# A change to a kernel

A Trainium2 kernel in Tile. Each change is traced through the code before it is run; then its result is given, and at the end why.

## The inputs

From the reference program:

~~~python
D_MODEL = 1024
BATCH = 1
SEQ = 1024
DEPTH = 1
N_MEM = 256
SB_HEADS = 8
SB_HEAD_DIM = 64
SB_WIDTH = SB_HEADS * SB_HEAD_DIM
ML_HEADS = 4
ML_HEAD_DIM = 128
ML_WIDTH = ML_HEADS * ML_HEAD_DIM
ML_CONV = 4
ML_CHUNK = 128
XA_HEADS = 4
XA_HEAD_DIM = 128
XA_WIDTH = XA_HEADS * XA_HEAD_DIM
N_BRANCH = 3
D_FF = 2816
FF_CONV = 3
Q_BLOCK = 128
EPS = 1e-6
IN_SIZES = (SB_WIDTH, SB_WIDTH, SB_WIDTH, ML_WIDTH, ML_WIDTH, ML_WIDTH, ML_WIDTH,
            ML_HEADS, ML_HEADS, XA_WIDTH, N_BRANCH * D_MODEL)
IN_TOTAL = sum(IN_SIZES)
kernel_name = 'stickbreak_mlstm_memxattn_convffn_hybrid'
_drawn_inputs = setup_inputs
def setup_inputs(seed: int = 0) -> dict:
    key = jax.random.key(seed)
    ks = jax.random.split(key, 24)
    def nrm(k, shape, scale):
        return jax.random.normal(k, shape, jnp.float32) * scale
    def gain(k, shape):
        return 1.0 + 0.02 * jax.random.normal(k, shape, jnp.float32)
    return {
        'x': nrm(ks[0], (BATCH, SEQ, D_MODEL), 1.0),
        'mem': nrm(ks[1], (BATCH, N_MEM, D_MODEL), 1.0),
        'g_mix': gain(ks[2], (DEPTH, D_MODEL)),
        'w_in': nrm(ks[3], (DEPTH, D_MODEL, IN_TOTAL), D_MODEL ** -0.5),
        'ml_conv_w': nrm(ks[4], (DEPTH, ML_CONV, 2 * ML_WIDTH), ML_CONV ** -0.5),
        'ml_conv_b': nrm(ks[5], (DEPTH, 2 * ML_WIDTH), 0.01),
        'ml_b_i': nrm(ks[6], (DEPTH, ML_HEADS), 0.1),
        'ml_b_f': jnp.linspace(3.0, 6.0, ML_HEADS, dtype=jnp.float32)[None, :] + nrm(ks[7], (DEPTH, ML_HEADS), 0.1),
        'ml_g_out': gain(ks[8], (DEPTH, ML_HEADS, ML_HEAD_DIM)),
        'g_mem': gain(ks[9], (DEPTH, D_MODEL)),
        'w_mem_kv': nrm(ks[10], (DEPTH, D_MODEL, 2 * XA_WIDTH), D_MODEL ** -0.5),
        'xa_g_q': gain(ks[11], (DEPTH, XA_HEAD_DIM)),
        'xa_g_k': gain(ks[12], (DEPTH, XA_HEAD_DIM)),
        'w_sb_out': nrm(ks[13], (DEPTH, SB_WIDTH, D_MODEL), SB_WIDTH ** -0.5),
        'w_ml_out': nrm(ks[14], (DEPTH, ML_WIDTH, D_MODEL), ML_WIDTH ** -0.5),
        'w_xa_out': nrm(ks[15], (DEPTH, XA_WIDTH, D_MODEL), XA_WIDTH ** -0.5),
        'w_o': nrm(ks[16], (DEPTH, D_MODEL, D_MODEL), D_MODEL ** -0.5),
        'g_ffn': gain(ks[17], (DEPTH, D_MODEL)),
        'w_up': nrm(ks[18], (DEPTH, D_MODEL, 2 * D_FF), D_MODEL ** -0.5),
        'ff_conv_w': nrm(ks[19], (DEPTH, FF_CONV, 2 * D_FF), FF_CONV ** -0.5),
        'ff_conv_b': nrm(ks[20], (DEPTH, 2 * D_FF), 0.01),
        'w_down': nrm(ks[21], (DEPTH, D_FF, D_MODEL), D_FF ** -0.5),
    }
def setup_inputs(seed=0):
    import zlib
    import numpy as np
    out = dict(_drawn_inputs(seed))
    spreads = {}
    factors = {'g_mix': 4.01,
     'ml_conv_b': 64.0,
     'ml_b_i': 200.0,
     'ml_g_out': 96.2,
     'g_mem': 8.0,
     'xa_g_q': 8.0,
     'xa_g_k': 8.0,
     'g_ffn': 13.711,
     'ff_conv_b': 27.327}
    for name, (base, spread) in spreads.items():
        noise = np.random.default_rng([zlib.crc32(name.encode()), seed]).standard_normal(out[name].shape)
        drawn = base * np.exp(spread * noise) if base else spread * noise
        out[name] = __import__('jax').numpy.asarray(drawn.astype(out[name].dtype))
    for name, factor in factors.items():
        out[name] = (out[name] * factor).astype(out[name].dtype)
    return out
~~~

## The kernel

This version passes the check below.

~~~python
import math
from contextlib import ExitStack
import concourse.bass as bass
import concourse.tile as tile
from concourse import mybir
from concourse.masks import make_identity
from concourse._compat import with_exitstack
F32 = mybir.dt.float32
F32R = mybir.dt.float32r
AF = mybir.ActivationFunctionType
ALU = mybir.AluOpType
AX = mybir.AxisListType
PSUM = bass.MemoryType.PSUM
DRAM = bass.MemoryType.DRAM
P = 128
D = 1024
S = 1024
HALF = 512
KT = D // P
NMEM = 256
SBH, SBD = 8, 64
MLH, MLD = 4, 128
XAH, XAD = 4, 128
DFF = 2816
NF = DFF // P
NCH = S // P
EPS = 1e-6
NG = 4
NEG = -1.0
C_GMIX, C_GMEM, C_GFFN, C_CW, C_CB, C_GOUT, C_GQ, C_GK, C_FW, C_FB, C_BI, C_BF, C_END = (
    0, 8, 16, 24, 56, 64, 68, 69, 70, 202, 246, 247, 248)
T_SBQ, T_SBK, T_MLQ, T_MLK, T_MLO, T_XAQ, T_GATE = 0, 4, 8, 12, 16, 20, 24
@with_exitstack
def tile_hybrid_layer(ctx: ExitStack, tc: tile.TileContext, xT, memT, vecs, w_t, w_n, w_kv, w_if,
                      w_br, w_o, w_up, w_dn, outT):
    nc = tc.nc
    const = ctx.enter_context(tc.tile_pool(name="const", bufs=1))
    sb = ctx.enter_context(tc.tile_pool(name="sb", bufs=1))
    mx = ExitStack()
    mlp = mx.enter_context(tc.tile_pool(name="mlp", bufs=1))
    ps = ctx.enter_context(tc.tile_pool(name="ps", bufs=2, space=PSUM))
    dr = ctx.enter_context(tc.tile_pool(name="dr", bufs=1, space=DRAM))
    uid = [0]
    def nm(s):
        uid[0] += 1
        return f"{s}_{uid[0]}"
    BUFS = {"h": 16, "pg": 16, "sf": 8, "raw": 2, "whi": 2, "wlo": 2, "hf": 6, "me": 2,
            "mw": 8, "sm": 22, "px": 2, "x2": 4}
    late = [None]
    def T(shape, tag, dt=F32, bufs=None):
        pool = {"mw": mlp, "mst": mlp, "ga": mlp, "gm": mlp,  "px": late[0]}.get(tag, sb)
        return pool.tile(shape, dt, tag=tag, name=nm(tag), bufs=bufs or BUFS[tag])
    def page(tag="pg", dt=F32):
        return T([P, S], tag, dt)
    def half(dt=F32):
        return T([P, HALF], "hf", dt)
    def sf(n=HALF):
        return T([P, n], "sf")
    def small(n, p=P):
        return T([p, n], "sm")
    def bank(tag):
        return ps.tile([P, HALF], F32, tag=tag, name=nm("ps_" + tag), bufs=2)
    def dtile(shape, name):
        return dr.tile(shape, F32, tag=name, name=name)
    def hs(h):
        return slice(h * HALF, (h + 1) * HALF)
    def ts(t):
        return slice(t * P, (t + 1) * P)
    ident = const.tile([P, P], F32, tag="ident", name="ident")
    make_identity(nc, ident)
    ones = const.tile([P, P], F32, tag="ones", name="ones")
    nc.vector.memset(ones, 1.0)
    ones_r = const.tile([P, 2], F32R, tag="ones_r", name="ones_r")
    nc.vector.tensor_copy(ones_r, ones[:, :2])
    nhalf = const.tile([P, 8], F32, tag="nhalf", name="nhalf")
    nc.vector.memset(nhalf, -0.5)
    vec = const.tile([P, C_END], F32, tag="vec", name="vec")
    def col(i, n=1):
        return vec[:, i:i + n]
    def split(src, hi, lo, eng=None):
        nc.scalar.activation(hi, src, AF.Copy)
        (eng or nc.vector).tensor_sub(lo, src, hi.bitcast(F32))
    def wsplit(src, tag=None, eng=None):
        raw = T([P, S], "raw")
        nc.sync.dma_start(raw, src)
        hi = T([P, S], tag or "whi", F32R)
        lo = T([P, S], tag or "wlo", F32R)
        split(raw, hi, lo, eng)
        return hi, lo
    def mm3(out, lh, ll, rh, rl, start, stop):
        nc.tensor.matmul(out, lh, rh, start=start, stop=False)
        nc.tensor.matmul(out, lh, rl, start=False, stop=False)
        nc.tensor.matmul(out, ll, rh, start=False, stop=stop)
    def rstd_cols(ps_cols, n, width):
        c = small(8)[:, :n]
        nc.vector.tensor_scalar(c, ps_cols, 1.0 / width, EPS, op0=ALU.mult, op1=ALU.add)
        r = small(8)[:, :n]
        nc.gpsimd.tensor_tensor(r, c, nhalf[:, :n], op=ALU.pow)
        return r
    def rstd_rows(acc, n):
        nt = n // P
        pc = bank("tr")
        for t in range(nt):
            nc.tensor.matmul(pc[:, t:t + 1], acc[:, ts(t)], ones[:, :1], start=True, stop=True)
        return spread(rstd_cols(pc[:, :nt], nt, D), nt)
    def spread(r, nt):
        n = nt * P
        dg = half()
        for t in range(nt):
            nc.vector.tensor_scalar(dg[:, ts(t)], ident, r[:, t:t + 1], None, op0=ALU.mult)
        pb = bank("tr")
        nc.tensor.matmul(pb[:, :n], ones, dg[:, :n], start=True, stop=True)
        return pb[:, :n]
    def norm_split(src, g, rows, hi, lo, eng=None):
        n = src.shape[-1]
        t = half()[:, :n]
        nc.vector.scalar_tensor_tensor(t, src, g, rows, op0=ALU.mult, op1=ALU.mult)
        split(t, hi, lo, eng)
    nc.sync.dma_start(vec, vecs)
    mraw = [page() for _ in range(2)]
    mh = [page(dt=F32R) for _ in range(2)]
    ml = [page(dt=F32R) for _ in range(2)]
    for i in range(2):
        nc.sync.dma_start(mraw[i].rearrange("p (k m) -> p k m", k=4),
                          memT[4 * i:4 * i + 4].rearrange("k p m -> p k m"))
        for k in range(4):
            c = slice(k * NMEM, (k + 1) * NMEM)
            g = col(C_GMEM + 4 * i + k)
            nc.scalar.activation(mh[i][:, c], mraw[i][:, c], AF.Copy, scale=g)
            nc.vector.scalar_tensor_tensor(ml[i][:, c], mraw[i][:, c], g, mh[i][:, c].bitcast(F32),
                                           op0=ALU.mult, op1=ALU.subtract)
    gqk = const.tile([P, 1], F32, tag="gqk", name="gqk")
    nc.vector.tensor_mul(gqk, col(C_GQ), col(C_GK))
    xkv_d = dtile([XAH, P, 2, NMEM], "xkv_d")
    def mem_stats():
        for i in range(2):
            nc.scalar.activation(mraw[i], mraw[i], AF.Square)
        a, b = mraw
        nc.vector.tensor_add(a, a, b)
        nc.vector.tensor_add(a[:, :512], a[:, :512], a[:, 512:])
        nc.vector.tensor_add(a[:, :256], a[:, :256], a[:, 256:512])
        pc = bank("tr")
        for t in range(2):
            nc.tensor.matmul(pc[:, t:t + 1], a[:, ts(t)], ones[:, :1], start=True, stop=True)
        return rstd_cols(pc[:, :2], 2, D)
    def mem_mm(which, tag):
        pm = [bank(tag) for _ in range(2)]
        for b in range(4):
            wh, wl = wsplit(w_kv[which, b])
            for m in range(2):
                for kk in range(2):
                    k = 2 * b + kk
                    c = slice((k % 4) * NMEM + m * P, (k % 4) * NMEM + (m + 1) * P)
                    mm3(pm[m], mh[k // 4][:, c], ml[k // 4][:, c], wh[:, hs(kk)], wl[:, hs(kk)],
                        k == 0, k == KT - 1)
        return pm
    def mem_keys(pm, rm):
        for m in range(2):
            ss = small(8)
            kn = half()
            for h in range(XAH):
                nc.scalar.activation(kn[:, ts(h)], pm[m][:, ts(h)], AF.Square, scale=rm[:, m:m + 1],
                                     accum_out=ss[:, h:h + 1])
            r = rstd_cols(ss[:, :XAH], XAH, XAD)
            for h in range(XAH):
                nc.vector.tensor_scalar(kn[:, ts(h)], pm[m][:, ts(h)], rm[:, m:m + 1], r[:, h:h + 1],
                                        op0=ALU.mult, op1=ALU.mult)
            pt = bank("tr")
            for h in range(XAH):
                nc.tensor.transpose(pt[:, ts(h)], kn[:, ts(h)], ident)
            kt = half()
            nc.vector.tensor_scalar(kt, pt, gqk, None, op0=ALU.mult)
            nc.sync.dma_start(xkv_d[:, :, 0, ts(m)].rearrange("h p m -> p h m"), kt.rearrange("p (h m) -> p h m", h=XAH))
    def mem_values(pm, rm):
        for m in range(2):
            v = half()
            nc.scalar.activation(v, pm[m], AF.Copy, scale=rm[:, m:m + 1])
            nc.sync.dma_start(xkv_d[:, :, 1, ts(m)].rearrange("h p v -> p h v"), v.rearrange("p (h v) -> p h v", h=XAH))
    hh = [page("h", F32R) for _ in range(KT)]
    hl = [page("h", F32R) for _ in range(KT)]
    def x_load(h):
        xr = []
        for i in range(4):
            t = page()
            nc.sync.dma_start(t.rearrange("p (k r) -> p k r", k=2),
                              xT[2 * i:2 * i + 2, :, hs(h)].rearrange("k p r -> p k r"))
            xr += [t[:, hs(0)], t[:, hs(1)]]
        return xr
    def x_norm(h, xr):
        a = None
        for k in range(KT):
            sq = sf()
            nc.scalar.activation(sq, xr[k], AF.Square)
            if a is None:
                a = sq
            else:
                nc.vector.tensor_add(a, a, sq)
        rows = rstd_rows(a, HALF)
        for k in range(KT):
            norm_split(xr[k], col(C_GMIX + k), rows, hh[k][:, hs(h)], hl[k][:, hs(h)],
                       nc.gpsimd if k % 2 else None)
    pk = mem_mm(0, "pj")
    xr = {1: x_load(1)}
    rm = mem_stats()
    x_norm(1, xr[1])
    pv = mem_mm(1, "z")
    xr[0] = x_load(0)
    mem_keys(pk, rm)
    x_norm(0, xr[0])
    mem_values(pv, rm)
    def proj(src, rh, rl, consume, halves=(1, 0), tag="pj"):
        wh, wl = wsplit(src)
        for h in halves:
            p = bank(tag() if callable(tag) else tag)
            for k in range(KT):
                mm3(p, wh[:, ts(k)], wl[:, ts(k)], rh[k][:, hs(h)], rl[k][:, hs(h)], k == 0, k == KT - 1)
            consume(h, p)
    def proj_in(i, consume):
        proj(w_t[i], hh, hl, consume)
    def proj_nat(which, consume):
        ws = [wsplit(w_n[which, b], None if b < 2 else "pg") for b in range(4)]
        for t in range(NCH - 1, -1, -1):
            p = bank("pj")
            for k in range(KT):
                wh, wl = ws[k // 2]
                mm3(p, hh[k][:, ts(t)], hl[k][:, ts(t)], wh[:, hs(k % 2)], wl[:, hs(k % 2)],
                    k == 0, k == KT - 1)
            consume(t, p)
    def sb_qk(p):
        qs = [page(dt=F32R) for _ in range(2)]
        ks = [page(dt=F32R) for _ in range(2)]
        kl = page(dt=F32R)
        A, B = slice(0, 64), slice(64, 128)
        def eq(h, b):
            c = hs(h)
            nc.scalar.activation(qs[0][A, c], b[A], AF.Copy)
            nc.scalar.activation(qs[1][B, c], b[B], AF.Copy)
            nc.vector.tensor_sub(qs[0][B, c], b[A], qs[0][A, c].bitcast(F32))
            nc.vector.tensor_sub(qs[1][A, c], b[B], qs[1][B, c].bitcast(F32))
        def ek(h, b):
            c = hs(h)
            nc.scalar.activation(ks[0][A, c], b[A], AF.Copy)
            nc.scalar.activation(ks[1][B, c], b[B], AF.Copy)
            nc.scalar.activation(ks[0][B, c], b[A], AF.Copy)
            nc.scalar.activation(ks[1][A, c], b[B], AF.Copy)
            nc.vector.tensor_sub(kl[A, c], b[A], ks[0][A, c].bitcast(F32))
            nc.vector.tensor_sub(kl[B, c], b[B], ks[1][B, c].bitcast(F32))
        proj_in(T_SBQ + p, eq)
        proj_in(T_SBK + p, ek)
        return qs, ks, kl
    y_d = [dtile([4, P, S], f"y{b}_d") for b in range(3)]
    def store_y(b, j, h, src_ps):
        t = T([P, HALF], "me")
        nc.scalar.activation(t, src_ps, AF.Copy)
        nc.sync.dma_start(y_d[b][j, :, hs(h)], t)
    def sb_attn(p, st):
        qs, ks, kl = st
        pv = None
        for rb in range(NCH - 1, -1, -1):
            nb = NCH - rb
            if rb % 4 == 3:
                pv = bank("pv")
            prev = [None, None]
            for o in range(0, nb, 4):
                m = min(4, nb - o)
                w = m * P
                c = slice((rb + o) * P, (rb + o) * P + w)
                wt = []
                for a in range(2):
                    q = slice(64 * a, 64 * a + 64)
                    g, f = sf(), sf(HALF + 1)
                    z = bank("z")
                    nc.tensor.matmul(z[:, :w], qs[a][:, ts(rb)], ks[a][:, c], start=True, stop=False)
                    nc.tensor.matmul(z[:, :w], qs[a][q, ts(rb)], kl[q, c], start=False, stop=True)
                    nc.scalar.activation(f[:, 1:w + 1], z[:, :w], AF.Sigmoid, scale=-0.125)
                    nc.scalar.activation(g[:, :w], z[:, :w], AF.Sigmoid, scale=0.125)
                    if o == 0:
                        nc.gpsimd.affine_select(out=f[:, 1:P + 1], in_=f[:, 1:P + 1], pattern=[[1, P]],
                                                compare_op=ALU.is_gt, fill=1.0, base=0, channel_multiplier=-1)
                        nc.gpsimd.affine_select(out=g[:, :P], in_=g[:, :P], pattern=[[1, P]],
                                                compare_op=ALU.is_gt, fill=0.0, base=0, channel_multiplier=-1)
                        nc.vector.memset(f[:, 0:1], 1.0)
                        init = 1.0
                    else:
                        nc.vector.tensor_copy(f[:, 0:1], prev[a])
                        init = f[:, 0:1]
                    nc.vector.tensor_tensor_scan(f[:, 1:w + 1], f[:, 1:w + 1], f[:, 1:w + 1], init,
                                                 op0=ALU.mult, op1=ALU.bypass)
                    nc.vector.tensor_mul(g[:, :w], g[:, :w], f[:, 0:w])
                    prev[a] = f[:, w:w + 1]
                    pt = bank("tr")
                    for j in range(m):
                        nc.tensor.transpose(pt[:, ts(j)], g[:, ts(j)], ident)
                    t = T([P, HALF], ("me", "hf")[a])
                    nc.scalar.activation(t[:, :w], pt[:, :w], AF.Copy)
                    wt.append(t)
                for j in range(m):
                    s = rb + o + j
                    for a in range(2):
                        nc.tensor.matmul(
                            pv[64 * a:64 * a + 64, ts(rb % 4)],
                            sbv[s // 2][:, s % 2, (2 * p + a) * 64:(2 * p + a + 1) * 64],
                            wt[a][:, ts(j)], start=(o + j == 0), stop=(o + j == nb - 1))
            if rb % 4 == 0:
                store_y(0, p, rb // 4, pv)
    st = sb_qk(0)
    sbv = [T([P, 2, HALF], "pg") for _ in range(4)]
    def ev_sbv(t, p):
        nc.scalar.activation(sbv[t // 2][:, t % 2, :], p, AF.Copy)
    proj_nat(0, ev_sbv)
    wraw = T([P, KT, 8], "hf")
    nc.sync.dma_start(wraw, w_if.rearrange("p (k n) -> p k n", n=8))
    wif = T([P, KT, P], "pg", F32R)
    nc.vector.memset(wif.bitcast(F32), 0.0)
    for g in range(2):
        src = wraw[:, :, 4 * g:4 * g + 4]
        hi = wif[:, :, 32 * g:32 * g + 4]
        nc.scalar.activation(hi, src, AF.Copy)
        nc.vector.tensor_sub(wif[:, :, 64 + 32 * g:68 + 32 * g], src, hi.bitcast(F32))
    if_d = dtile([2, MLH, S], "if_d")
    for h in (1, 0):
        p = bank("pj")
        for k in range(KT):
            nc.tensor.matmul(p[:100], wif[:, k, :100], hh[k][:, hs(h)], start=(k == 0), stop=False)
            nc.tensor.matmul(p[:100], wif[:, k, :100], hl[k][:, hs(h)], start=False, stop=(k == KT - 1))
        for g in range(2):
            a, b = half(), half()
            nc.scalar.activation(a[:MLH], p[64 + 32 * g:68 + 32 * g], AF.Copy)
            nc.vector.scalar_tensor_tensor(b[:MLH], p[32 * g:32 * g + 4], vec[:MLH, C_BI + g:C_BI + g + 1],
                                           a[:MLH], op0=ALU.add, op1=ALU.add)
            nc.sync.dma_start(if_d[g, :, hs(h)], b[:MLH])
    R = NCH * MLH
    def rows_tile():
        return T([R, P], "mw")
    gi, gf = rows_tile(), rows_tile()
    for g, t in ((0, gi), (1, gf)):
        nc.sync.dma_start(t, if_d[g].rearrange("h (c t) -> c h t", t=P))
    e = rows_tile()
    nc.scalar.activation(e, gf, AF.Abs)
    nc.scalar.activation(e, e, AF.Exp, scale=-1.0)
    u = rows_tile()
    nc.vector.tensor_scalar(u, e, 1.0, None, op0=ALU.add)
    lu = rows_tile()
    nc.scalar.activation(lu, u, AF.Ln)
    nc.vector.scalar_tensor_tensor(e, u, 1.0, e, op0=ALU.subtract, op1=ALU.subtract)
    nc.vector.reciprocal(u, u)
    nc.vector.tensor_mul(e, e, u)
    nc.vector.tensor_sub(lu, lu, e)
    bcur = rows_tile()
    nc.vector.scalar_tensor_tensor(bcur, gf, 0.0, lu, op0=ALU.min, op1=ALU.subtract)
    def suffix(cur, op):
        s = 1
        while s < P:
            nxt = rows_tile()
            nc.vector.tensor_tensor(nxt[:, :P - s], cur[:, :P - s], cur[:, s:], op=op)
            nc.vector.tensor_copy(nxt[:, P - s:], cur[:, P - s:])
            cur = nxt
            s *= 2
        return cur
    bcum = suffix(bcur, ALU.add)
    ga = T([R, P], "ga", bufs=1)
    nc.vector.tensor_sub(ga, gi, bcum)
    amax = suffix(ga, ALU.max)
    bl_d = dtile([2, R], "bl_d")
    nc.sync.dma_start(bl_d[0].rearrange("(r o) -> r o", o=1), bcum[:, 0:1])
    nc.sync.dma_start(bl_d[1].rearrange("(r o) -> r o", o=1), amax[:, 0:1])
    last = small(16, MLH)
    for g in range(2):
        nc.sync.dma_start(last[:, 8 * g:8 * g + 8].rearrange("h (c o) -> h c o", o=1),
                          bl_d[g].rearrange("(c h o) -> h c o", h=MLH, o=1))
    mp = small(8, MLH)
    nc.vector.memset(mp, 0.0)
    for c in range(NCH - 1, 0, -1):
        nc.vector.tensor_scalar(mp[:, c - 1:c], mp[:, c:c + 1], last[:, 8 + c:9 + c], last[:, c:c + 1],
                                op0=ALU.max, op1=ALU.add)
    mp_d = dtile([NCH, MLH], "mp_d")
    nc.sync.dma_start(mp_d.rearrange("c (h o) -> h c o", o=1), mp.rearrange("h (c o) -> h c o", o=1))
    mprev = small(1, R)
    nc.sync.dma_start(mprev, mp_d.rearrange("c (h o) -> (c h) o", o=1))
    gm = T([R, P], "gm", bufs=1)
    nc.vector.tensor_scalar(gm, amax, mprev, -1.0, op0=ALU.max, op1=ALU.mult)
    ge = rows_tile()
    nc.scalar.activation(ge, gm, AF.Exp, bias=mprev)
    gw = rows_tile()
    nc.scalar.activation(gw, ga, AF.Exp, bias=gm[:, 0:1])
    gfl = rows_tile()
    nc.vector.tensor_sub(gfl, gm, bcum)
    nc.scalar.activation(gfl, gfl, AF.Exp)
    me_d = dtile([2, R, P], "me_d")
    nc.sync.dma_start(me_d[0], gm)
    nc.sync.dma_start(me_d[1], ge)
    pt = bank("tr")
    for i, t in enumerate((ga, gw, gfl)):
        nc.tensor.transpose(pt[:, i * R:(i + 1) * R], t, ident[:R, :R])
    cols = const.tile([P, 3, R], F32, tag="cols", name="cols")
    nc.vector.tensor_copy(cols.rearrange("p a r -> p (a r)"), pt[:, :3 * R])
    for p in range(4):
        sb_attn(p, st)
        if p < 3:
            st = sb_qk(p + 1)
    v_d = dtile([NCH, P, HALF], "v_d")
    def ev_v(t, p):
        v = half()
        nc.scalar.activation(v, p, AF.Copy)
        nc.sync.dma_start(v_d[t], v)
    proj_nat(1, ev_v)
    gate_d = dtile([3 * KT, P, S], "gate_d")
    def gate_out(i, h, src, dst):
        nc.scalar.activation(dst, src, AF.Tanh, scale=0.5)
        nc.sync.dma_start(gate_d[i, :, hs(h)], dst)
    for i in range(NG):
        proj_in(T_GATE + i, lambda h, p, i=i: gate_out(i, h, p, half()))
    cyc = [0, 0]
    BANKS = ["pj", "z", "tr", "pv"]
    def any_bank():
        cyc[1] += 1
        return bank(BANKS[cyc[1] % len(BANKS)])
    def pair(tag):
        t = T([P, 2, HALF], tag, F32R)
        return t[:, 0], t[:, 1]
    def quarter(tag):
        return [pair(tag) for _ in range(4)]
    def qring(src):
        cyc[0] += 1
        t = pair(("whi", "wlo")[cyc[0] % 2])
        split(src, *t)
        return t
    def prod(a, b):
        p = any_bank()
        for k in range(4):
            mm3(p, a[0][:, ts(k)], a[1][:, ts(k)], *b[k], k == 0, k == 3)
        return p
    def pool_op(out, x, y, op):
        nc.gpsimd.tensor_tensor(out, x, y, op=op)
    def seven(tag, w1, w2, x, consume, early=False):
        raw = []
        for w in (w1, w2):
            if tag == "x2":
                raw += [T([P, HALF], tag) for _ in range(2)]
                for i in range(2):
                    nc.sync.dma_start(raw[i - 2], w[:, hs(i)])
            else:
                r = T([P, S], tag)
                nc.sync.dma_start(r, w)
                raw += [r[:, hs(0)], r[:, hs(1)]]
        a1, b1, a2, b2 = raw
        p1 = prod(qring(a1), x["au"])
        e1, c11 = sf()[:, :HALF], sf()[:, :HALF]
        nc.scalar.activation(e1, p1, AF.Copy)
        p2 = prod(qring(b1), x["bu"])
        nc.vector.tensor_add(c11, e1, p2)
        if early:
            s1, s2 = half(), half()
        else:
            sA = T([P, 2, HALF], "pg")
            s1, s2 = sA[:, 0], sA[:, 1]
        pool_op(s1, a2, b2, ALU.add)
        pool_op(s2, s1, a1, ALU.subtract)
        yield
        p5 = prod(qring(s1), x["t1"])
        p6 = prod(qring(s2), x["t2"])
        consume(0, 1, c11)
        u4, c22 = sf()[:, :HALF], sf()[:, :HALF]
        nc.vector.tensor_add(e1, e1, p6)
        nc.vector.tensor_add(u4, e1, p5)
        yield
        sB = T([P, 2, HALF], "pg")
        s3, s4 = sB[:, 0], sB[:, 1]
        pool_op(s3, a1, a2, ALU.subtract)
        p7 = prod(qring(s3), x["t3"])
        nc.vector.tensor_add(e1, e1, p7)
        nc.vector.tensor_add(c22, u4, p7)
        pool_op(s4, b1, s2, ALU.subtract)
        p3 = prod(qring(s4), x["bl"])
        nc.vector.tensor_add(u4, u4, p3)
        consume(0, 0, u4)
        p4 = prod(qring(b2), x["t4"])
        nc.vector.tensor_add(e1, e1, p4)
        consume(1, 1, e1)
        consume(1, 0, c22)
        yield
    RAWS = ["raw", "pg"]
    def halves_of(k0, h):
        return [(hh[k][:, hs(h)], hl[k][:, hs(h)]) for k in range(k0, k0 + 4)]
    gx = {"au": halves_of(0, 1), "bu": halves_of(4, 1), "bl": halves_of(4, 0), "t3": halves_of(0, 0)}
    for n in ("t1", "t2", "t4"):
        gx[n] = quarter("pg")
    def f32(ap):
        return ap.bitcast(F32)
    for k in range(4):
        au, bu, bl, al = (gx[n][k] for n in ("au", "bu", "bl", "t3"))
        t, w = sf()[:, :HALF], sf()[:, :HALF]
        nc.vector.tensor_sub(t, f32(al[0]), f32(au[0]))
        pool_op(w, f32(al[1]), f32(au[1]), ALU.subtract)
        nc.vector.tensor_add(t, t, w)
        split(t, *gx["t1"][k])
        nc.vector.tensor_sub(t, f32(bl[0]), t)
        nc.vector.tensor_add(t, t, f32(bl[1]))
        split(t, *gx["t2"][k])
        nc.vector.tensor_sub(w, f32(bu[0]), t)
        nc.vector.tensor_add(w, w, f32(bu[1]))
        split(w, *gx["t4"][k])
        nc.vector.tensor_sub(t, t, f32(au[0]))
        nc.vector.tensor_sub(t, t, f32(au[1]))
        split(t, *al)
    un = [0]
    def unit(i, j, consume):
        for _ in seven(RAWS[un[0] % 2], w_t[i], w_t[j], gx, consume):
            pass
        un[0] += 1
    gn = [NG]
    def gate_unit():
        i = gn[0]
        gn[0] += 2
        unit(T_GATE + i, T_GATE + i + 1, lambda j, h, c: gate_out(i + j, h, c, c))
    KAP = (0.5, 0.5 / math.sqrt(MLD))
    cw = const.tile([P, 40], F32, tag="cw", name="cw")
    for g in range(2):
        for a, b, n in ((0, C_CW, 16), (32, C_CB, 4)):
            nc.vector.tensor_scalar(cw[:, a + g * n:a + (g + 1) * n], col(b + g * n, n), KAP[g], None,
                                    op0=ALU.mult)
    def conv(h, p, taps, bias, out, halo):
        n = len(taps)
        nc.scalar.activation(out, p, AF.Identity, bias=bias, scale=taps[0])
        for s in range(1, n):
            nc.vector.scalar_tensor_tensor(out[:, :HALF - s], p[:, s:], taps[s], out[:, :HALF - s],
                                           op0=ALU.mult, op1=ALU.add)
        if h == 1:
            nc.vector.tensor_copy(halo[:, :n - 1], p[:, :n - 1])
        else:
            for s in range(1, n):
                nc.vector.scalar_tensor_tensor(out[:, HALF - s:], halo[:, :s], taps[s], out[:, HALF - s:],
                                               op0=ALU.mult, op1=ALU.add)
    qk_d = dtile([2 * MLH, P, S], "qk_d")
    o_d = dtile([MLH, P, S], "o_d")
    def ml_qk(i):
        halo = [small(4), small(4)]
        def ev(g, h, p):
            j = 4 * g + i
            taps = [cw[:, 4 * j + 3 - s:4 * j + 4 - s] for s in range(4)]
            y, th = half(), half()
            conv(h, p, taps, cw[:, 32 + j:33 + j], y, halo[g])
            nc.scalar.activation(th, y, AF.Tanh, scale=0.5 / KAP[g])
            nc.vector.scalar_tensor_tensor(y, th, 1.0, y, op0=ALU.add, op1=ALU.mult)
            nc.sync.dma_start(qk_d[j, :, hs(h)], y)
        unit(T_MLQ + i, T_MLK + i, ev)
    def ml_o(j):
        def ev(g, h, p):
            nc.scalar.activation(p, p, AF.Tanh, scale=0.5)
            nc.vector.tensor_scalar(p, p, 1.0, 0.5, op0=ALU.add, op1=ALU.mult)
            nc.sync.dma_start(o_d[j + g, :, hs(h)], p)
        unit(T_MLO + j, T_MLO + j + 1, ev)
    def ml_chunk(g, c, state):
        hd = (2 * g, 2 * g + 1)
        qk = T([P, 2, 2, P], "x2")
        for i in range(2):
            nc.sync.dma_start(qk[:, i], qk_d[4 * i + 2 * g:4 * i + 2 * g + 2, :, ts(c)].rearrange("h p t -> p h t"))
        q, k = qk[:, 0], qk[:, 1]
        vx = T([P, 2, 129], "hf")
        nc.gpsimd.memset(vx[:, :, 128:129], 1.0)
        nc.sync.dma_start(vx[:, :, :P], v_d[c, :, 256 * g:256 * g + 256].rearrange("p (h v) -> p h v", h=2))
        og = T([P, 2, P], "mw")
        nc.sync.dma_start(og, o_d[2 * g:2 * g + 2, :, ts(c)].rearrange("h p t -> p h t"))
        me = T([P, 2, 2, P], "me")
        for i in range(2):
            nc.sync.dma_start(me[:, i].rearrange("p h t -> p (h t)"),
                              me_d[i, 4 * c + 2 * g:4 * c + 2 * g + 2].rearrange("h t -> (h t)")
                              .partition_broadcast(P))
        nc.gpsimd.affine_select(out=me[:, 0], in_=me[:, 0], pattern=[[0, 2], [-1, P]], compare_op=ALU.is_ge,
                                fill=-1e30, base=0, channel_multiplier=1)
        dt_ = T([P, 2, P], "mw")
        qt = T([P, 2, P], "mw")
        for i, h in enumerate(hd):
            r = 4 * c + h
            nc.scalar.activation(dt_[:, i], me[:, 0, i], AF.Exp, bias=cols[:, 0, r:r + 1])
            nc.gpsimd.tensor_mul(qt[:, i], q[:, i], me[:, 1, i])
        pz = bank("z")
        for i in range(2):
            nc.tensor.matmul(pz[:, ts(i)], k[:, i], q[:, i], start=True, stop=True)
        nc.vector.tensor_mul(dt_.rearrange("p h t -> p (h t)"), dt_.rearrange("p h t -> p (h t)"), pz[:, :2 * P])
        pn = bank("pv")
        first = state[0] is None
        for i, h in enumerate(hd):
            o_ = pn[:, i * 129:(i + 1) * 129]
            if not first:
                nc.tensor.matmul(o_, qt[:, i], state[0][:, i], start=True, stop=False)
            nc.tensor.matmul(o_, dt_[:, i], vx[:, i], start=first, stop=True)
        if c > 0:
            kw = T([P, 2, P], "mw")
            pk = bank("tr")
            for i, h in enumerate(hd):
                nc.tensor.transpose(pk[:, ts(i)], k[:, i], ident)
            for i, h in enumerate(hd):
                r = 4 * c + h
                nc.vector.tensor_scalar(kw[:, i], pk[:, ts(i)], cols[:, 1, r:r + 1], None, op0=ALU.mult)
            pst = bank("z")
            for i, h in enumerate(hd):
                nc.tensor.matmul(pst[:, i * 129:(i + 1) * 129], kw[:, i], vx[:, i], start=True, stop=True)
            new = T([P, 2, 129], "mst", bufs=2) if first else state[0]
            for i in range(2):
                s_ = pst[:, i * 129:(i + 1) * 129]
                if first:
                    nc.vector.tensor_copy(new[:, i], s_)
                else:
                    nc.vector.scalar_tensor_tensor(new[:, i], new[:, i], me[:, 1, i, 0:1], s_,
                                                   op0=ALU.mult, op1=ALU.add)
            state[0] = new
        pn2 = pn[:, :258].rearrange("p (h v) -> p h v", h=2)
        rd = small(2)
        r0 = 4 * c + 2 * g
        nc.vector.scalar_tensor_tensor(rd, pn2[:, :, 128], -1.0, cols[:, 2, r0:r0 + 2],
                                       op0=ALU.mult, op1=ALU.max)
        nc.vector.tensor_tensor(rd, rd, pn2[:, :, 128], op=ALU.max)
        nc.vector.reciprocal(rd, rd)
        ss = small(2)
        yn = T([P, 2, P], "mw")
        for i in range(2):
            nc.scalar.activation(yn[:, i], pn2[:, i, :P], AF.Square, scale=rd[:, i:i + 1],
                                 accum_out=ss[:, i:i + 1])
        rr = rstd_cols(ss, 2, MLD)
        for i in range(2):
            nc.vector.tensor_scalar(yn[:, i], pn2[:, i, :P], rd[:, i:i + 1], rr[:, i:i + 1],
                                    op0=ALU.mult, op1=ALU.mult)
        py = bank("tr")
        for i in range(2):
            nc.tensor.transpose(py[:, ts(i)], yn[:, i], ident)
        for i, h in enumerate(hd):
            nc.vector.scalar_tensor_tensor(og[:, i], py[:, ts(i)], col(C_GOUT + h), og[:, i], op0=ALU.mult, op1=ALU.mult)
        nc.sync.dma_start(y_d[1][2 * g:2 * g + 2, :, ts(c)].rearrange("h p t -> p h t"), og)
    for i in range(4):
        ml_qk(i)
        gate_unit()
    for i in (0, 2):
        ml_o(i)
    state = [[None], [None]]
    for c in range(NCH - 1, -1, -1):
        for g in range(2):
            ml_chunk(g, c, state[g])
    xq_d = dtile([XAH, P, S], "xq_d")
    def xa_q(h0):
        def ev(g, h, p):
            sq = half()
            nc.scalar.activation(sq, p, AF.Square)
            pc = bank("tr")
            nc.tensor.matmul(pc, ones, sq, start=True, stop=True)
            nc.vector.tensor_scalar(sq, pc, 1.0 / XAD, EPS, op0=ALU.mult, op1=ALU.add)
            nc.gpsimd.tensor_tensor(sq, sq, nhalf[:, :1].to_broadcast([P, HALF]), op=ALU.pow)
            nc.vector.scalar_tensor_tensor(p, p, 1.0 / math.sqrt(XAD), sq, op0=ALU.mult, op1=ALU.mult)
            nc.sync.dma_start(xq_d[h0 + g, :, hs(h)], p)
        unit(T_XAQ + h0, T_XAQ + h0 + 1, ev)
    def xa_attn(h):
        kv = T([P, 2, NMEM], "x2")
        nc.sync.dma_start(kv, xkv_d[h])
        for hf in (1, 0):
            q = half()
            nc.sync.dma_start(q, xq_d[h, :, hs(hf)])
            pts = [bank("tr") for _ in range(2)]
            for t2 in range(2):
                z = bank("z")
                for i in range(2):
                    nc.tensor.matmul(z[:, i * NMEM:(i + 1) * NMEM], q[:, ts(2 * t2 + i)], kv[:, 0],
                                     start=True, stop=True)
                mx, sm = small(2), small(2)
                nc.vector.reduce_max(mx, z.rearrange("p (t m) -> p t m", t=2), axis=AX.X)
                nc.vector.tensor_scalar(mx, mx, -1.0, None, op0=ALU.mult)
                pr = sf()
                for i in range(2):
                    c = slice(i * NMEM, (i + 1) * NMEM)
                    nc.scalar.activation(pr[:, c], z[:, c], AF.Exp, bias=mx[:, i:i + 1], accum_out=sm[:, i:i + 1])
                nc.vector.reciprocal(sm, sm)
                for i in range(2):
                    c = slice(i * NMEM, (i + 1) * NMEM)
                    nc.vector.tensor_scalar(pr[:, c], pr[:, c], sm[:, i:i + 1], None, op0=ALU.mult)
                for i in range(2):
                    for m in range(2):
                        nc.tensor.transpose(pts[m][:, ts(2 * t2 + i)],
                                            pr[:, i * NMEM + m * P:i * NMEM + (m + 1) * P], ident)
            pv = bank("pv")
            for m in range(2):
                pT = sf()
                nc.scalar.activation(pT, pts[m], AF.Copy)
                nc.tensor.matmul(pv, kv[:, 1, ts(m)], pT, start=(m == 0), stop=(m == 1))
            store_y(2, h, hf, pv)
    for h in (0, 2):
        xa_q(h)
    for h in range(XAH):
        xa_attn(h)
    for _ in range((3 * KT - gn[0]) // 2):
        gate_unit()
    mx.close()
    late[0] = ctx.enter_context(tc.tile_pool(name="late", bufs=1))
    merged = [page() for _ in range(KT)]
    def get_gate(i):
        th = {}
        for h in (1, 0):
            th[h] = half()
            nc.sync.dma_start(th[h], gate_d[i, :, hs(h)])
        return th
    ths = {i: get_gate(i) for i in range(2)}
    ys = None
    for i in range(3 * KT):
        b, n = i // KT, i % KT
        if n == 0:
            ys = [wsplit(y_d[b][j], "h" if b else "pg") for j in range(4)]
        if n % 2 == 0:
            wh, wl = wsplit(w_br[b, n // 2])
        th = ths.pop(i)
        for h in (1, 0):
            p = bank("pj")
            for j in range(4):
                c = slice(((n % 2) * 4 + j) * P, ((n % 2) * 4 + j + 1) * P)
                mm3(p, wh[:, c], wl[:, c], ys[j][0][:, hs(h)], ys[j][1][:, hs(h)], j == 0, j == 3)
            dst = merged[n][:, hs(h)]
            if b == 0:
                nc.vector.scalar_tensor_tensor(dst, th[h], 1.0, p, op0=ALU.add, op1=ALU.mult)
            else:
                nc.vector.scalar_tensor_tensor(th[h], th[h], 1.0, p, op0=ALU.add, op1=ALU.mult)
                nc.vector.tensor_add(dst, dst, th[h])
        if i + 2 < 3 * KT:
            ths[i + 2] = get_gate(i + 2)
    m_hi = [page("pg", F32R) for _ in range(KT)]
    m_lo = [page("h", F32R) for _ in range(KT)]
    for h in (1, 0):
        for n in range(KT):
            split(merged[n][:, hs(h)], m_hi[n][:, hs(h)], m_lo[n][:, hs(h)])
    x1_d = dtile([KT, P, S], "x1_d")
    full = {1: [page() for _ in range(4)]}
    def fullk(h, k):
        return full[h][k // 2][:, hs(k % 2)]
    def h2_full(h, rows, x1s, k):
        nc.vector.scalar_tensor_tensor(fullk(h, k), x1s[k], col(C_GFFN + k), rows, op0=ALU.mult, op1=ALU.mult)
    def h2_upper(rows, x1s, k):
        h2_full(1, rows, x1s, k)
        split(fullk(1, k), *(bau, bbu)[k // 4][k % 4])
    bau, bbu = quarter("pg"), quarter("h")
    for h in (1, 0):
        x1s = []
        acc = half()
        def ev(d):
            def f(h, p):
                xr = half()
                nc.sync.dma_start(xr, xT[d, :, hs(h)])
                x1 = T([P, HALF], "x2") if h == 0 and d < 4 else sf()[:, :HALF]
                nc.vector.scalar_tensor_tensor(x1, p, 0.5, xr, op0=ALU.mult, op1=ALU.add)
                nc.sync.dma_start(x1_d[d, :, hs(h)], x1)
                x1s.append(x1)
                if d == 0:
                    nc.scalar.activation(acc, x1, AF.Square)
                else:
                    nc.scalar.activation(xr, x1, AF.Square)
                    nc.vector.tensor_add(acc, acc, xr)
            return f
        for d in range(KT):
            proj(w_o[d], m_hi, m_lo, ev(d), halves=(h,))
            if h == 0 and d > 0:
                if d == 1:
                    rows = rstd_rows(kept[0], HALF)
                for k in range(KT * (d - 1) // 7, KT * d // 7):
                    h2_upper(rows, kept[1], k)
        kept = (acc, x1s)
    act_d = dtile([NF, P, S], "act_d")
    RAWS[1:] = ("px", "x2")
    def ffn_up(f):
        ys = {}
        halo = [small(4), small(4)]
        def ev(g, h, p):
            i = g * NF + f
            taps = [col(C_FW + 3 * i + 2 - s) for s in range(3)]
            y = half() if g == 0 else T([P, HALF], "me")
            conv(h, p, taps, col(C_FB + i), y, halo[g])
            if g == 0:
                ys[h] = y
            else:
                nc.scalar.activation(y, y, AF.Silu)
                pool_op(ys[h], y, ys[h], ALU.mult)
                nc.sync.dma_start(act_d[f, :, hs(h)], ys[h])
        return seven(RAWS[f % 3], w_up[f], w_up[NF + f], fx, ev, f < 2)
    fx = {}
    NE = 3
    rows = rstd_rows(kept[0], HALF)
    up = [ffn_up(f) for f in range(NF)]
    full[0] = [page("h") for _ in range(4)]
    t1, t2 = quarter("h"), quarter("h")
    bbl, t3 = quarter("pg"), quarter("pg")
    fx.update(au=bau, bu=bbu, bl=bbl, t1=t1, t2=t2, t3=t3)
    for u in up[:NE]:
        next(u)
    for k in range(4):
        h2_full(0, rows, kept[1], k)
        nc.vector.tensor_sub(fullk(1, k), fullk(0, k), fullk(1, k))
        split(fullk(1, k), *t1[k])
    for k in range(4):
        h2_full(0, rows, kept[1], 4 + k)
        nc.vector.tensor_sub(fullk(1, k), fullk(0, 4 + k), fullk(1, k))
        split(fullk(1, k), *t2[k])
    next(up[0])
    for k in range(4):
        nc.vector.tensor_sub(fullk(1, 4 + k), fullk(1, 4 + k), fullk(1, k))
    next(up[1])
    for k in range(4):
        nc.vector.tensor_sub(fullk(0, k), fullk(0, 4 + k), fullk(0, k))
        split(fullk(0, k), *t3[k])
    for k in range(4):
        split(fullk(0, 4 + k), *bbl[k])
    next(up[2])
    t4 = fx["t4"] = quarter("h")
    for k in range(4):
        split(fullk(1, 4 + k), *t4[k])
    for i, u in enumerate(up):
        for _ in u:
            pass
    held = {}
    def act_pair(f2):
        if f2 not in held:
            out = []
            for f in (2 * f2, 2 * f2 + 1):
                raw = T([P, S], "px")
                nc.sync.dma_start(raw, act_d[f])
                tag = "h" if f < 8 else "pg"
                hi, lo = page(tag, F32R), page(tag, F32R)
                split(raw, hi, lo)
                out.append((hi, lo))
            if f2 < 7 or f2 == 10:
                held[f2] = out
            return out
        return held[f2]
    for dh in range(2):
        pb = [bank(t) for _ in range(2) for t in ("pj", "z", "tr", "pv")]
        order = list(range(11)) if dh == 0 else [10, 0, 7, 1, 8, 2, 9, 3, 4, 5, 6]
        def down(f2, wt, ac, d, h):
            for ff in range(2):
                c = slice(ff * HALF + d * P, ff * HALF + (d + 1) * P)
                mm3(pb[2 * d + h], wt[0][:, c], wt[1][:, c], ac[ff][0][:, hs(h)], ac[ff][1][:, hs(h)],
                    f2 == order[0] and ff == 0, f2 == order[-1] and ff == 1)
        for i in range(0, len(order) - 2):
            f2 = order[i]
            wt, ac = wsplit(w_dn[dh, f2]), act_pair(f2)
            for d in range(4):
                for h in range(2):
                    down(f2, wt, ac, d, h)
        end = [(f2, wsplit(w_dn[dh, f2]), act_pair(f2)) for f2 in order[-2:]]
        for d in range(4):
            for h in range(2):
                for f2, wt, ac in end:
                    down(f2, wt, ac, d, h)
                dd = 4 * dh + d
                t = half()
                nc.sync.dma_start(t, x1_d[dd, :, hs(h)])
                nc.vector.tensor_add(t, t, pb[2 * d + h])
                nc.sync.dma_start(outT[dd, :, hs(h)], t)
def _lay_out(inp):
    import numpy as np
    f = {k: np.asarray(v) for k, v in inp.items()}
    def tiles(w):
        n = w.shape[1] // P
        return w.reshape(KT, P, n, P).transpose(2, 1, 0, 3).reshape(n, P, KT * P)
    def wide(w):
        return w.reshape(4, 2, P, HALF).transpose(0, 2, 1, 3).reshape(4, P, 2 * HALF)
    def cols(v):
        return v.reshape(-1, P).T
    a = {}
    a["xT"] = f["x"][0][::-1].T.reshape(KT, P, S)
    a["memT"] = f["mem"][0].T.reshape(KT, P, NMEM)
    w = f["w_in"][0]
    o = [0]
    for n in (512, 512, 512, 512, 512, 512, 512, 4, 4, 512, 3072):
        o.append(o[-1] + n)
    sbq, sbk, sbv, mlq, mlk, mlv, mlo, mli, mlf, xaq, gate = (w[:, o[i]:o[i + 1]] for i in range(11))
    a["w_t"] = np.concatenate([tiles(t) for t in (sbq, sbk, mlq, mlk, mlo, xaq, gate)])
    a["w_n"] = np.stack([wide(sbv), wide(mlv)])
    kv = f["w_mem_kv"][0]
    a["w_kv"] = np.stack([wide(kv[:, :512]), wide(kv[:, 512:])])
    a["w_if"] = np.concatenate([mli, mlf], axis=1).reshape(KT, P, 8).transpose(1, 0, 2).reshape(P, KT * 8)
    a["w_br"] = np.stack([
        f[n][0].reshape(4, P, 4, 2, P).transpose(2, 1, 3, 0, 4).reshape(4, P, S)
        for n in ("w_sb_out", "w_ml_out", "w_xa_out")])
    a["w_o"] = tiles(f["w_o"][0])
    a["w_up"] = tiles(f["w_up"][0])
    a["w_dn"] = f["w_down"][0].reshape(NF // 2, 2, P, 2, HALF).transpose(3, 0, 2, 1, 4).reshape(2, NF // 2, P, S)
    z = np.zeros((P, C_END), np.float32)
    z[:, C_GMIX:C_GMIX + 8] = cols(f["g_mix"][0])
    z[:, C_GMEM:C_GMEM + 8] = cols(f["g_mem"][0])
    z[:, C_GFFN:C_GFFN + 8] = cols(f["g_ffn"][0])
    z[:, C_CW:C_CW + 32] = f["ml_conv_w"][0].T.reshape(8, P, 4).transpose(1, 0, 2).reshape(P, 32)
    z[:, C_CB:C_CB + 8] = cols(f["ml_conv_b"][0])
    z[:, C_GOUT:C_GOUT + 4] = f["ml_g_out"][0].T
    z[:, C_GQ] = f["xa_g_q"][0]
    z[:, C_GK] = f["xa_g_k"][0]
    z[:, C_FW:C_FW + 132] = f["ff_conv_w"][0].T.reshape(44, P, 3).transpose(1, 0, 2).reshape(P, 132)
    z[:, C_FB:C_FB + 44] = cols(f["ff_conv_b"][0])
    z[:MLH, C_BI] = f["ml_b_i"][0]
    z[:MLH, C_BF] = f["ml_b_f"][0]
    a["vecs"] = z
    return {k: np.ascontiguousarray(v) for k, v in a.items()}
_ARGS = ("xT", "memT", "vecs", "w_t", "w_n", "w_kv", "w_if", "w_br", "w_o", "w_up", "w_dn")
def kernel(**inputs):
    import numpy as np
    import concourse.bacc as bacc
    from concourse.bass_utils import run_bass_kernel_spmd
    nc = bacc.Bacc("TRN2", target_bir_lowering=False, num_devices=1)
    laid = _lay_out(inputs)
    arrays, args = {}, []
    for name in _ARGS:
        v = laid[name]
        arrays[f"in_{name}_dram"] = v
        args.append(nc.dram_tensor(f"in_{name}_dram", v.shape, mybir.dt.from_np(v.dtype), kind="ExternalInput").ap())
    args.append(nc.dram_tensor("out_0_dram", (KT, P, S), F32, kind="ExternalOutput").ap())
    with tile.TileContext(nc) as tc:
        tile_hybrid_layer(tc, *args)
    r = run_bass_kernel_spmd(nc, [arrays], core_ids=[0])
    o = r.results[0]["out_0_dram"].reshape(D, S)
    return np.ascontiguousarray(o.T[::-1])[None]
~~~

## The check

Each version is built for the chip and then run in the instruction-level simulator with its race detector on. The run must end, and the outputs must be finite and agree with the reference within bounds. A version can fail by a data race, a semaphore race, a deadlock, NaN or inf, wrong values, a read of memory that it has not written, or a refusal by the build. The simulator fills memory that was never written with NaN and refuses most reads of bytes that still belong to an earlier tile. Tile gives a tile its slot at its first write; tiles of one tag take their slots in the order in which the code first writes them, while other ready work may be reordered; a deadlock over slots is found when the kernel is built. The race detector takes semaphore waits and drains, with what follows from them, as order. Queue order serves between TensorE's matmuls and transposes, except in the row-tile case below; on another engine it does not order a compute instruction's write after an earlier compute instruction's read, whatever the distance. It also counts as data races, when nothing orders them, two engines on one PSUM bank and 32-partition quadrant, reads included; two matmuls from different row tiles of one tiling mode into one bank and quadrant; and two Pool instructions in which different Q7 cores both read or both write the same 16 partitions, the cores being counted from each operand's start partition. A wait on an engine's compute instruction covers its earlier compute instructions. Most reads of SBUF or PSUM bytes last written under another tensor's name are refused, padding included.

## Change 1, to the kernel above

~~~diff
--- before.py
+++ after.py
@@ -637,18 +637,21 @@
         for g in range(2):
             ml_chunk(g, c, state[g])
     xq_d = dtile([XAH, P, S], "xq_d")
+    ss_d = dtile([XAH, S], "ss_d")
     def xa_q(h0):
         def ev(g, h, p):
+            nc.sync.dma_start(xq_d[h0 + g, :, hs(h)], p)
             sq = half()
             nc.scalar.activation(sq, p, AF.Square)
             pc = bank("tr")
-            nc.tensor.matmul(pc, ones, sq, start=True, stop=True)
-            nc.vector.tensor_scalar(sq, pc, 1.0 / XAD, EPS, op0=ALU.mult, op1=ALU.add)
-            nc.gpsimd.tensor_tensor(sq, sq, nhalf[:, :1].to_broadcast([P, HALF]), op=ALU.pow)
-            nc.vector.scalar_tensor_tensor(p, p, 1.0 / math.sqrt(XAD), sq, op0=ALU.mult, op1=ALU.mult)
-            nc.sync.dma_start(xq_d[h0 + g, :, hs(h)], p)
+            nc.tensor.matmul(pc[:1], ones[:, :1], sq, start=True, stop=True)
+            nc.scalar.activation(sq[:1], pc[:1], AF.Copy)
+            nc.sync.dma_start(ss_d[h0 + g:h0 + g + 1, hs(h)], sq[:1])
         unit(T_XAQ + h0, T_XAQ + h0 + 1, ev)
     def xa_attn(h):
+        ss, rs = small(8), small(8)
+        nc.sync.dma_start(ss, ss_d[h].rearrange("(t p) -> p t", p=P))
+        nc.vector.tensor_scalar(rs, rstd_cols(ss, 8, XAD), 1.0 / math.sqrt(XAD), None, op0=ALU.mult)
         kv = T([P, 2, NMEM], "x2")
         nc.sync.dma_start(kv, xkv_d[h])
         for hf in (1, 0):
@@ -657,16 +660,18 @@
             pts = [bank("tr") for _ in range(2)]
             for t2 in range(2):
                 z = bank("z")
+                t0 = 4 * hf + 2 * t2
                 for i in range(2):
                     nc.tensor.matmul(z[:, i * NMEM:(i + 1) * NMEM], q[:, ts(2 * t2 + i)], kv[:, 0],
                                      start=True, stop=True)
                 mx, sm = small(2), small(2)
                 nc.vector.reduce_max(mx, z.rearrange("p (t m) -> p t m", t=2), axis=AX.X)
-                nc.vector.tensor_scalar(mx, mx, -1.0, None, op0=ALU.mult)
+                nc.vector.scalar_tensor_tensor(mx, mx, -1.0, rs[:, t0:t0 + 2], op0=ALU.mult, op1=ALU.mult)
                 pr = sf()
                 for i in range(2):
                     c = slice(i * NMEM, (i + 1) * NMEM)
-                    nc.scalar.activation(pr[:, c], z[:, c], AF.Exp, bias=mx[:, i:i + 1], accum_out=sm[:, i:i + 1])
+                    nc.scalar.activation(pr[:, c], z[:, c], AF.Exp, bias=mx[:, i:i + 1],
+                                         scale=rs[:, t0 + i:t0 + i + 1], accum_out=sm[:, i:i + 1])
                 nc.vector.reciprocal(sm, sm)
                 for i in range(2):
                     c = slice(i * NMEM, (i + 1) * NMEM)
~~~

### Trace

1. The hunks, in order.
   - `ss_d = dtile([XAH, S], "ss_d")`: a new DRAM tile of 4 x 1024 fp32 in pool `dr`, under its own tag.
   - `xa_q.ev`: the store of `p` to `xq_d` moves to the front and `p` is no longer normalised. The `ones` matmul shrinks to `pc[:1]` with `ones[:, :1]`. ScalarE copies `pc[:1]` to `sq[:1]`, and a DMA stores that row. The GpSimd pow and two VectorE operations go.
   - Head of `xa_attn`: two `sm` tiles `ss` and `rs`, a DMA `ss_d[h].rearrange("(t p) -> p t", p=P)` into `ss`, `rstd_cols(ss, 8, XAD)`, and a multiply into `rs`.
   - Inner loop: `t0 = 4 * hf + 2 * t2`. `mx` is multiplied by -1 and `rs[:, t0:t0 + 2]`, and Exp gains `scale=rs[:, t0 + i:t0 + i + 1]`.

2. Is `p` something a DMA can read? `unit` calls `seven`, whose consumes pass `c11`, `u4`, `e1` and `c22`. All are `sf()[:, :HALF]` SBUF tiles, so no PSUM operand reaches the DMA. Is any of them rewritten after its consume? `c11` is final before `consume(0, 1, c11)`. `u4` is consumed after its p3 add, `e1` after its p4 add, and `c22` is written once. The early store and the Square only read `p`. This closes.

3. Shapes of the new matmul: `ones[:, :1]` is [128, 1], `sq` is [128, 512], and the output `pc[:1]` is [1, 512] fp32, which is one 2 KiB bank. K is 128, so there is one full row tile. `start=True` clears the `has_written` bits of the bank on quadrant 0, and the matmul overwrites the 512 columns of partition 0. ScalarE then reads partition 0 only, which the matmul wrote, so no unwritten PSUM byte is read.

4. `nc.scalar.activation(sq[:1], pc[:1], AF.Copy)` overwrites partition 0 of `sq`, which the matmul reads as its moving operand. Can the write come first? The copy's input is that matmul's output, so Tile's dependency on `pc` makes it wait for the matmul, and the write after read on `sq` is tracked as well. The DMA source `sq[:1]` and the destination `ss_d[h0 + g:h0 + g + 1, hs(h)]` are both [1, 512], contiguous along the last dimension. This closes.

5. Is all of `ss_d` written before it is read? `xa_q(0)` gives rows 0 and 1, and `xa_q(2)` rows 2 and 3. `seven` calls (0,1), (0,0), (1,1) and (1,0), so both halves of both rows are stored. All `xa_q` calls precede the first `xa_attn`, and `ss_d` is a Tile DRAM tile, so the load waits for its writers.

6. Slots of `sm`: there are 22. One head first writes `ss`, then `c` and `r` in `rstd_cols`, then `rs`, then four pairs `mx, sm`, which makes 12. `rs` is the only long holder and is released after the fourth Exp pair. While it is held, 11 other tiles of that head fit. The next head's `ss` may load early, but nothing the current head needs waits on it, so no cycle forms. `hf` and `tr` keep the same number of tiles.

7. Arithmetic. `ss[p, t] = ss_d[h, 128 t + p]`. Column `2 * t2 + i` of the query half `hf` is global tile `4 * hf + 2 * t2 + i`, which is `t0 + i`. First trip: hf = 1, t2 = 0, t0 = 4. Middle: hf = 1, t2 = 1, t0 = 6. Last: hf = 0, t2 = 1, t0 = 2, columns 2 and 3. These agree with `hs(hf)` of `xq_d`. `rstd_cols` gives (ss/128 + EPS)^-0.5, with `nhalf[:, :8]` exactly wide enough. Then `rs` is that over sqrt(128), the factor formerly put on `p`. `rs` is positive, so max(z) times rs is the maximum of the scaled row, and Exp sees `rs*z - rs*max`. The values match the former form.

8. Operand legality in the loop. `mx` and `rs` are SBUF and both start at partition 0, so no split-quadrant VectorE pair arises. The in-place `mx` names the same elements. The Trainium skill says an ACTIVATE's scale and bias may each be a [128, 1] pointer operand, and `rs[:, t0 + i:t0 + i + 1]` is one. GpSimd pow in `rstd_cols` reads SBUF `c` and `nhalf` from partition 0.

9. The remaining new access is `nc.sync.dma_start(ss, ss_d[h].rearrange("(t p) -> p t", p=P))`. The source pattern is [step 1, count 128], [step 128, count 8], and `ss` is [128, 8] with unit step last. The source's last dimension therefore strides 512 bytes. Does the kernel have another DMA whose last dimension strides? Candidates are `last` from `bl_d`, and `mp_d` from `mp`.
   - `last`: `"(c h o) -> h c o", h=MLH, o=1`, with the other side rearranged to `"h (c o) -> h c o"`.
   - `mp_d`: `"c (h o) -> h c o", o=1`, again with `mp` reshaped to match.
   - `bl_d[0]` and `mprev` end in `o` too, but there it also supplies the [R, 1] shape.
   
   For `last` and `mp_d` the two-dimensional shapes already agree, [4, 8] on each side. The `o` adds nothing to the data movement, only a last dimension of size 1 and step 1. Other transposed views, such as `"h (c t) -> c h t"` and `"k p m -> p k m"`, keep a unit-step last dimension.

10. What does the strided last dimension cost? By the Trainium skill's DMA page it lowers to one descriptor per element, and the advice is to rearrange so that the last dimension is contiguous. Here that is 1024 four-byte reads, 64 per engine over 16 engines, far under 65,535, so no hang follows. The transfer would be right in value. The suspicion left is a builder check on DMA patterns with a non-unit last step. The Trainium skill does not state a refusal. The extra `o=1` on both sides of two same-shaped transfers has no purpose in the code other than meeting such a check, and the new load is the only DMA without it.

11. Weighing. Dataflow, slots, PSUM use, engine legality and arithmetic all close (steps 2 to 8), so no race, hang or wrong value is expected if the kernel builds. The riskiest access is the `"(t p) -> p t"` load, the sole DMA whose last dimension is strided and more than one element long. A refusal would come at the build, before anything runs. The evidence is the passing code's form rather than a printed rule, so the forecast is a likely build refusal at that line, with a pass as the main alternative.

Verdict before the run: the build refuses it (chance of passing: 36 in 100).

### Result

The version passed the check.

## Why change 1 passed

A near version produced NaN or inf:

~~~text
NonfiniteError: xq_d_6662 has 65536 nan elements, 100%
~~~

From that version to this one:

~~~diff
--- before.py
+++ after.py
@@ -641,4 +641,5 @@
     def xa_q(h0):
         def ev(g, h, p):
+            nc.sync.dma_start(xq_d[h0 + g, :, hs(h)], p)
             sq = half()
             nc.scalar.activation(sq, p, AF.Square)
~~~

The change deletes the old closing store of normalised `p`. The place that could break most easily is therefore the first line of the new `ev`, `nc.sync.dma_start(xq_d[h0 + g, :, hs(h)], p)`. It is the only writer of `xq_d`, which `xa_attn` still reads by `nc.sync.dma_start(q, xq_d[h, :, hs(hf)])`.

`seven` consumes (0,1), (0,0), (1,1) and (1,0). With `h0` 0 and 2, that makes eight stores of [128, 512], covering all four heads and both halves. `p` is raw, and the normalisation returns as `rs` in the Exp scale and in `mx`.

The near version has no such line, so nothing writes `xq_d`. Its message counts 65536 elements, which is 128 x 512, one `q` load, 100% NaN. That load is likely head 0 with `hf` 1, the first in code order; the message does not name it. The deciding rule is the check's own: memory never written holds NaN.

The strided load `ss_d[h].rearrange("(t p) -> p t", p=P)` built and gave right values. The DMA page states a cost of one descriptor per element for a strided last dimension, not a refusal.

On a chip. No chip run of this version is shown, and a pass in the simulator leaves that open.

The trace in hindsight. Steps 10 and 11 went wrong. The facts of step 9 hold, but step 10 said the extra `o=1` "has no purpose in the code other than meeting such a check", and step 11 made that inferred check the forecast. No printed rule refuses a strided last dimension. Step 10 itself had already taken from the DMA page that it lowers to one descriptor per element, and its 64 reads per engine is a sound count far under 65,535. That page's wording describes a slow but working transfer.

No step asked who writes `xq_d` before `xa_attn` loads it. Step 2 asked only whether a DMA can read `p` and whether `p` is rewritten after its consume, and step 5 traced the writers of `ss_d` alone. The four consume calls listed in step 5 would have closed `xq_d` too. The counts in steps 6 and 7 hold.

To carry over. When a change moves or replaces the last store of a DRAM tile that a later stage still loads, find that tile's remaining writer and count its coverage. A strided last dimension in a DMA is a cost on the DMA page, and odd styling elsewhere in a kernel does not by itself prove a refusal.
